# A change to a kernel

A Trainium2 kernel in raw Bass. Each change is traced through the code before it is run; then its result is given, and at the end why.

## The inputs

From the reference program:

~~~python
D_MODEL = 1024
BATCH = 1
SEQ = 1024
DEPTH = 1
DEC_BATCH = 1
DEC_SEQ = 32
PAST_LEN = 256
CHUNK = 64
HEAD_DIM = 64
A_HEADS = D_MODEL // (2 * HEAD_DIM)
A_KV_HEADS = max(1, A_HEADS // 4)
WINDOW = 128
A_PREV_CHUNKS = -(-WINDOW // CHUNK)
A_ROWS = A_PREV_CHUNKS * CHUNK
B_HEADS = D_MODEL // (2 * HEAD_DIM)
B_PREV_CHUNKS = 8
B_ROWS = B_PREV_CHUNKS * CHUNK
REL_CLIP = 128
ROT_DIM = HEAD_DIM // 4
ROPE_THETA = 500000.0
N_GROUPS = 4
EXPERTS_PER_GROUP = 8
TOP_K = 2
EXPERT_FF = D_MODEL // 4
RMS_EPS = 1e-6
MASK_VALUE = -1e30
A_Q = A_HEADS * HEAD_DIM
A_KV = A_KV_HEADS * HEAD_DIM
B_W = B_HEADS * HEAD_DIM
IN_SPLITS = (A_Q, A_Q + A_KV, A_Q + 2 * A_KV, A_Q + 2 * A_KV + B_W, A_Q + 2 * A_KV + 2 * B_W)
IN_WIDTH = A_Q + 2 * A_KV + 3 * B_W
MIX_WIDTH = A_Q + B_W
kernel_name = 'hymba_swa_sink_chunkband_hmoe_step'
~~~

The reference program's inputs, by name, type and shape:

~~~text
x_prompt: float32 [1, 1024, 1024]
x_sample: float32 [1, 32, 1024]
cache_a_k: float32 [1, 1, 128, 2, 64]
cache_a_v: float32 [1, 1, 128, 2, 64]
cache_b_k: float32 [1, 1, 256, 8, 64]
cache_b_v: float32 [1, 1, 256, 8, 64]
norm1: float32 [1, 1024]
w_in: float32 [1, 1024, 2304]
q_norm_a: float32 [1, 64]
k_norm_a: float32 [1, 64]
q_norm_b: float32 [1, 64]
k_norm_b: float32 [1, 64]
sinks_a: float32 [1, 8]
rel_bias_b: float32 [1, 8, 257]
out_norm_a: float32 [1, 512]
out_norm_b: float32 [1, 512]
w_out: float32 [1, 1024, 1024]
norm2: float32 [1, 1024]
w_router_group: float32 [1, 1024, 4]
b_router_group: float32 [1, 4]
w_router_expert: float32 [1, 4, 1024, 8]
b_router_expert: float32 [1, 4, 8]
w_gate: float32 [1, 4, 8, 1024, 256]
w_up: float32 [1, 4, 8, 1024, 256]
w_down: float32 [1, 4, 8, 256, 1024]
~~~

## The kernel

This version passes the check below. Parts that the changes do not touch are left out, as marked.

~~~python
import numpy as np
import concourse.bass as bass
from concourse import mybir
from contextlib import ExitStack
F32 = mybir.dt.float32
BF16 = mybir.dt.bfloat16
I32 = mybir.dt.int32
ALU = mybir.AluOpType
ACT = mybir.ActivationFunctionType
AXX = mybir.AxisListType.X
D = 1024
P = 128
KD = D // P
SEQ, DEC = 1024, 32
NT = SEQ // P + 1
ROWS = NT * P
HD = 64
HEADS = 8
CACHE_A, CACHE_B = 128, 256
EPS = 1e-6
ARENA = 53200
NG, NE, FF = 4, 32, 256
NR = NG + NE
UNIT = 32
CAP = 3 * UNIT
NSTEP = NE * CAP // P
NOVER = 24
RING = 6
KW = 5 * P
EW = 2 * KD * FF + 2 * D
W_PART = ((0, KD * FF), (KD * FF, 2 * KD * FF), (2 * KD * FF, EW))
FAR = 1 << 20
BIG = 1e30
CHUNK = (512, 256, 512, 512, 512)
Z_BANK = (0, 1, 2, 3, 1)
CHUNK_AT = (0, 4096, 6144, 10240, 14336)
TILE = (0, 1, 2, 3, 4, 5, 6, 8, 7)
PLACE = (0, 1, 2, 3, 4, 5, 6, 8, 7)
SAMPLE, LAST = NT - 2, NT - 1
EARLY = NT - 2
class Chain:
    def __init__(self, eng, sem):
        self.eng, self.sem, self.base, self.k, self.i, self.per = eng, sem, 0, 0, None, 0
    def enter(self, i, per):
        self.i, self.per, self.k, self.base = i, per, 0, self.base + self.k
    def leave(self, times):
        assert self.k == self.per, (self.k, self.per)
        self.base, self.k, self.i = self.base + times * self.per, 0, None
    def link(self, ins):
        ins.then_inc(self.sem, 1)
        self.k += 1
        v = self.base + self.k
        v = v if self.i is None else self.i * self.per + v
        self.eng.wait_ge(self.sem, v)
def tile_keys(t):
    if t == NT - 1:
        return ([(ROWS, CACHE_A), (SEQ, DEC)], [(ROWS, CACHE_B), (SEQ, DEC)])
    a, b = max(0, t - 1), max(0, t - 4)
    return ([(a * P, (t + 1 - a) * P)], [(b * P, (t + 1 - b) * P)])
def expert_of(s, q):
    return (4 * s + q) // 3
def experts_of(s):
    return sorted({expert_of(s, q) for q in range(4)})
def first_step(e):
    return 3 * e // 4
def last_step(e):
    return (3 * e + 2) // 4
def build(nc, d, o):
    ctx = ExitStack()
    with ctx:
        def sem(name):
            return ctx.enter_context(nc.semaphore(name))
        arena = ctx.enter_context(nc.sbuf_tensor("arena", [P, ARENA], F32))
        ps = ctx.enter_context(nc.psum_tensor("ps", [P, 8 * 512], F32))
        top = [0]
        def place(n, at=None):
            a = top[0] if at is None else at
            if at is None:
                top[0] += n
            assert a + n <= ARENA, (a, n)
            return arena[:, a:a + n]
# ... lines 82 to 112 left out
        KC = ROWS + CACHE_B
        ktb = place(4 * KC).rearrange("p (g c) -> p g c", g=4)
        KCA = ROWS + CACHE_A
# ... lines 116 to 161 left out
        def rt(n):
            return place(NT * n).rearrange("p (t c) -> p t c", t=NT)
        def pair():
            return place(NT * 2).rearrange("p (t k) -> p t k", k=2)
# ... lines 166 to 207 left out
        def bank(n, a=0, b=512):
            return ps[:, n * 512 + a:n * 512 + b]
        o_ps = bank(4, 3 * P, 4 * P)
        pv_ps = bank(7, 0, P)
        PT_BANK = (4, 5)
        def scores_at(m, r, width):
            if m == 0:
                return (640, 1024)[r]
            return 0 if r == 0 else 2048 - max(width, 512)
        h2d = nc.dram_tensor("h2_rows", [ROWS, D], F32).ap()
# ... lines 218 to 257 left out
        s_so = sem("mixer_squares_summed")
        s_og = sem("mixer_out_normed")
# ... lines 260 to 263 left out
        s_ppa = sem("sample_parts_copied")
        s_op = sem("out_projected")
        s_x2 = sem("residual_added")
        s_s2 = sem("residual_squares_summed")
# ... lines 268 to 328 left out
        C_TR = 5
        units = [(t, m, 2 * p + r) for t in range(NT) for p in range(4) for m in (0, 1) for r in range(2)]
        NU = len(units)
        NV = NU // 2
        def unit_info(u):
            t, m, h = units[u]
            segs = tile_keys(TILE[t])[m]
            tiles, c = [], 0
            for col, n in segs:
                for k in range(0, n, P):
                    tiles.append((c + k, (col + k) // P, min(P, n - k)))
                c += n
            return t, m, h, segs, tiles, c
        def stat_at(m, h):
            return h // 4 * 8 + m * 4 + h % 4
        FIRST_OUT = 15
        HALVES = ({14: 1, 15: 2, 16: 1, 17: 1, 18: 1, 19: 1, 20: 1}, {22: 1, 23: 2, 24: 1, 25: 1, 26: 1, 27: 1, 28: 1})
        HALVES_5 = ({14: 1, 15: 2, 16: 1, 17: 2, 18: 1, 19: 1}, {20: 1, 21: 1, 22: 1, 23: 2, 24: 1, 25: 1, 26: 1})
        HALVES_6 = ({12: 1, 13: 2, 14: 1, 15: 2, 16: 1, 17: 1}, {19: 1, 20: 1, 21: 2, 22: 1, 23: 2, 24: 1})
        def when(t):
            if t == SAMPLE:
                return dict(adds=(12, 14), squares=15, norm=16, turns=(4, 5, 9, 10), router=21, logits=None)
            if t == SAMPLE - 1:
                return dict(adds=(17, 24), squares=25, norm=26, turns=(4, 5, 14, 15), router=31, logits=33)
            if t == SAMPLE - 2:
                return dict(adds=(19, 26), squares=27, norm=28, turns=(4, 6, 15, 16), router=33, logits=41)
            if t == SAMPLE - 3:
                return dict(adds=(20, 28), squares=29, norm=30, turns=(4, 6, 16, 17), router=35, logits=43)
            return dict(adds=(20, 28), squares=29, norm=30, turns=(4, 6, 16, 18), router=37, logits=45)
        def weights_of(t, g):
            for n, at in enumerate(HALVES_6 if t == SAMPLE - 1 else HALVES_5 if t == SAMPLE - 2 else HALVES):
                n0 = 0
                for s, count in at.items():
                    if s == g:
                        return n, n0, n0 + count
                    n0 += count
            return None
        def turn_of(v):
            for t in range(LAST):
                i = v - 8 * (t + 1)
                turns = when(t)["turns"]
                if i in turns:
                    return turns.index(i) // 2, t, turns.index(i) % 2
            return None
        def pt_of(u):
            _, m, h = units[u]
            return (pt_a, pt_b)[m][:, h % 2]
        def first_bias(t, m):
            t = TILE[t]
            if t == NT - 1:
                return 0 if m == 0 else 2 * P
            return ((1 - min(t, 1)) if m == 0 else (4 - min(t, 4))) * P
        def pieces(do, u):
            for t in (u // 16 - 3, u // 16 - 2, u // 16 - 1):
                if 0 <= t < LAST:
                    do(t, u - 16 * (t + 1))
        block = ctx.enter_context(nc.Block())
        @block.sync
        def _(sp_):
            def load_x(t, j):
                sp_.dma_start(xt[:, j], d["xT"][t]).then_inc(s_xt[j], 16)
                sp_.dma_start(xr[:, j], d["x"][t]).then_inc(s_xr[j], 16)
# ... lines 391 to 423 left out
            def store_rows(t):
                sp_.wait_ge(s_x2, 2 * (t + 1))
                sp_.dma_start(o["y"][TILE[t] * P:(TILE[t] + 1) * P, :], row[:, t]).then_inc(s_x2o, 16)
                sp_.wait_ge(s_h2, t + 1)
                sp_.dma_start(h2d[TILE[t] * P:(TILE[t] + 1) * P, :], h2[:, t % 2]).then_inc(s_h2o[t % 2], 16)
# ... lines 429 to 433 left out
            def load_expert(e):
                if e >= RING:
                    sp_.wait_ge(s_y, 2 * (last_step(e - RING) + 1))
                for part, (c0, c1) in enumerate(W_PART):
                    sp_.dma_start(ring[e % RING][:, c0:c1], d["wexp"][e, :, c0:c1]).then_inc(s_w[e % RING][part], 16)
            for t in range(NT):
                if t >= 2:
# ... lines 441 to 449 left out
            for e in range(1, 5):
                load_expert(e)
            sp_.wait_ge(s_op, 2 * NT)
            for e in range(5, NE):
                load_expert(e)
# ... lines 455 to 469 left out
            def scale_x(wait, j):
                pool.wait_ge(s_xt[j], wait)
                nc.gpsimd.tensor_tensor(xt[:, j], xt[:, j], gain, ALU.mult).then_inc(s_xg, 1)
# ... lines 473 to 493 left out
            def gather(s):
                pool.indirect_dma_start(
                    out=xg[:, s % 3], out_offset=None, in_=h2d,
                    in_offset=bass.IndirectOffsetOnAxis(ap=slot_token[:, s:s + 1], axis=0),
                    bounds_check=row_bound, oob_is_err=False).then_inc(s_g[s % 3], 16)
            def scatter(s):
                pool.wait_ge(s_ya, s + 1)
                pool.wait_ge(s_yv, s + 1)
                if s >= 2:
                    pool.wait_ge(s_add[s % 2], 16 * (s // 2))
                pool.indirect_dma_start(
                    out=o["y"], out_offset=bass.IndirectOffsetOnAxis(ap=slot_token[:, s:s + 1], axis=0),
                    in_=yb[:, (s + 2) % 3], in_offset=None, bounds_check=row_bound,
                    oob_is_err=False, compute_op=ALU.add).then_inc(s_add[s % 2], 16)
# ... lines 508 to 550 left out
        def _(act):
# ... lines 552 to 570 left out
            def rstd(out, ms):
                chain.link(nc.scalar.activation(out, ms, ACT.Ln, bias=eps))
                return nc.scalar.activation(out, out, ACT.Exp, scale=-0.5)
            def square_x(wait, sq1, j):
                act.wait_ge(s_xr[j], wait)
                nc.scalar.activation(xr[:, j], xr[:, j], ACT.Square, scale=D ** -0.5,
                                     accum_out=ssx[:, j:j + 1]).then_inc(s_ssx, 5)
                act.wait_ge(s_ssx, sq1)
                rstd(rsx[:, j:j + 1], ssx[:, j:j + 1]).then_inc(s_rsx, 1)
            def part_out(c):
                for q in range(4):
                    act.wait_ge(s_zq[q], c + 1)
                if c >= 2:
                    act.wait_ge(s_z, 5 * (NT - 1) + c)
                nc.scalar.activation(parts[:, c % 2, 0:CHUNK[c]], bank(5 + c % 2, 0, CHUNK[c]), ACT.Copy).then_inc(s_zpc, 1)
            def heads_rstd(m, t1):
                act.wait_ge(s_ssq[m], t1)
                h0, h1 = ((0, 10), (10, 26))[m]
                rstd(rs26[:, h0:h1], ss26[:, h0:h1]).then_inc(s_rsq[m], 1)
            def chunks_out(t5, t4, t1, tt, j):
# ... lines 591 to 594 left out
                for c, dst in enumerate((z[:, j, 0:512], None, z[:, j, 640:1152], z[:, j, 1152:1664], vbt)):
                    if isinstance(tt, int) and tt == NT - 1:
                        for n in ((0, 1) if c == 0 else (c + 1,)):
                            if n < 5:
# ... lines 599 to 608 left out
            def transposes_out(t4, tt, col):
                act.wait_ge(s_tr, t4 + C_TR + 1)
                q = qt[:, PLACE[tt], 0:4, :] if isinstance(tt, int) else qt[:, bass.ds(tt, 1), 0:4, :].rearrange("p a g c -> p (a g) c")
                nc.scalar.activation(q, bank(5).rearrange("p (g c) -> p g c", g=4), ACT.Copy,
                                     scale=HD ** -0.5).then_inc(s_tea, 1)
                act.wait_ge(s_tr, t4 + C_TR + 3)
                nc.scalar.activation(ktb[:, :, bass.ds(col, P)], bank(6).rearrange("p (g c) -> p g c", g=4),
                                     ACT.Copy).then_inc(s_tea, 1)
            square_x(16, 6, 0)
            chunks_out(0, C_TR - 4, 1, 0, 0)
            act.dma_start(sum_a, d["sum4"]).then_inc(s_suma, 16)
            act.dma_start(maska, d["maska"]).then_inc(s_mask, 16)
            act.dma_start(maskb, d["maskb"]).then_inc(s_mask, 16)
            act.dma_start(ktb[:, :, ROWS:], d["ckb"]).then_inc(s_cache, 16)
            act.dma_start(kta[:, ROWS:], d["cka"]).then_inc(s_cache, 16)
            act.dma_start(vb[:, NT:, :], d["cvb"]).then_inc(s_cache, 16)
            act.dma_start(va[:, NT, :], d["cva"]).then_inc(s_cache, 16)
            def two_tiles(i):
                for j in range(2):
                    square_x(i * 16 + (16 if j == 0 else 32), i * 10 + (5 * j + 11), 1 - j)
                    chunks_out(i * 10 + 5 * (j + 1), i * 8 + (4 * j + C_TR), i * 2 + (j + 2), i * 2 + (j + 1), 1 - j)
                    transposes_out(i * 8 + 4 * j, i * 2 + j, i * 256 + j * P)
            with act.Fori(0, 3) as i:
                chain.enter(i, 6)
                two_tiles(i)
                chain.leave(3)
            two_tiles(3)
            transposes_out(4 * (NT - 1), NT - 1, (NT - 1) * P)
            def pair_out(v):
                if not 0 <= v < NV:
                    return
                for x in s_pv:
                    act.wait_ge(x, v + 1)
                if v >= 2:
                    act.wait_ge(s_ob, v - 1)
                nc.scalar.activation(outt[:, v % 2], pv_ps, ACT.Copy).then_inc(s_ott, 1)
            def copy_pt(u):
                if not 0 <= u < NU:
                    return
                _, _, _, _, tiles, _ = unit_info(u)
                cut = (len(tiles) + 1) // 2
                act.wait_ge(s_pt, u + 1)
                rest = tiles[cut:]
                if not rest:
                    act.sem_inc(s_pta, 1)
                    return
                if u >= 4:
                    act.wait_ge(s_pv[u % 2], u // 2 - 1)
                c0 = 0
                full = [x for x in rest if x[2] == P]
                ins = None
                if full:
                    c0 = len(full) * P
                    ins = nc.scalar.activation(pt_of(u)[:, cut * P:cut * P + c0], bank(5, 0, c0), ACT.Copy)
                if len(full) < len(rest):
                    n = rest[-1][2]
                    ins = nc.scalar.activation(pt_of(u)[0:n, cut * P + c0:cut * P + c0 + P], bank(5, c0, c0 + P)[0:n], ACT.Copy)
                ins.then_inc(s_pta, 1)
            def probs(u):
                if u >= NU:
                    return
                t, m, h, segs, tiles, width = unit_info(u)
                act.wait_ge(s_sp, u + 1)
                c = stat_at(m, h)
                shift = negm[:, t % 2, c:c + 1]
                nc.scalar.activation(sp[:, u % 4, 0:width], sp[:, u % 4, 0:width], ACT.Exp, scale=-1.0,
                                     bias=shift, accum_out=psum_e[:, t % 2, c:c + 1]).then_inc(s_p, 1)
                if m == 0:
                    if t >= 1:
                        act.wait_ge(s_on, u // 2 - 7)
                    nc.scalar.activation(esink[:, h:h + 1], sinks[:, h:h + 1], ACT.Exp, bias=shift).then_inc(s_es, 1)
            def squares_out(t):
                act.wait_ge(s_on, 8 * (t + 1))
                if t >= 1:
                    act.wait_ge(s_og, 2 * t)
                for m in range(2):
                    ins = nc.scalar.activation(junk[:, 512 * m:512 * m + 512], row[:, t, 512 * m:512 * m + 512], ACT.Square,
                                               scale=512 ** -0.5, accum_out=sso[:, m:m + 1])
                chain.link(ins)
                rstd(rso, sso).then_inc(s_so, 1)
            def act_pieces(t, g):
                if t == SAMPLE and g in (11, 13):
                    n = (g - 11) // 2
                    for q in range(4):
                        act.wait_ge(s_pq[q], n + 1)
                    nc.scalar.activation(junk[:, 512 * n:512 * n + 512], bank(6), ACT.Copy).then_inc(s_ppa, 1)
                if g == when(t)["squares"]:
                    act.wait_ge(s_x2, 2 * (t + 1))
                    chain.link(nc.scalar.activation(junk, row[:, t], ACT.Square, scale=D ** -0.5, accum_out=ss2))
                    rstd(rs2, ss2).then_inc(s_s2, 1)
            def turned_out(v):
                turn = turn_of(v)
                if turn is None:
                    return
                kind, t, half = turn
                made, done = ((s_t1, s_ota), (s_t2, s_h2a))[kind]
                act.wait_ge(made, 2 * t + half + 1)
                if kind == 0 and half == 0 and t >= 2:
                    for r in range(2):
                        act.wait_ge(s_r[r], t - 1)
                nc.scalar.activation(turned[t % 2][:, 4 * half:4 * half + 4], bank(5).rearrange("p (g c) -> p g c", g=4),
                                     ACT.Copy).then_inc(done, 1)
            probs(0)
            probs(1)
            for v in range(NV + 3):
                pair_out(v - 3)
                copy_pt(2 * v - 2)
                turned_out(v)
                probs(2 * v + 2)
                if v % 8 == 3 and v >= 8:
                    squares_out(v // 8 - 1)
                pieces(act_pieces, 2 * v)
                copy_pt(2 * v - 1)
                probs(2 * v + 3)
                pieces(act_pieces, 2 * v + 1)
            def choice_exps(n):
                t0, t1 = ((0, EARLY), (EARLY, NT))[n]
                act.wait_ge(s_gx, n + 1)
                nc.scalar.activation(gex[:, t0:t1], gex[:, t0:t1], ACT.Exp).then_inc(s_gxe, 1)
            def second_exps(n):
                t0, t1 = ((0, EARLY), (EARLY, NT))[n]
                act.wait_ge(s_v12, n + 1)
                nc.scalar.activation(e12[:, t0:t1], e12[:, t0:t1], ACT.Exp).then_inc(s_v12e, 1)
            squares_out(LAST)
            act.wait_ge(s_t1, 2 * LAST + 1)
            for r in range(2):
                act.wait_ge(s_r[r], LAST - 1)
            nc.scalar.activation(turned[LAST % 2][:, 0:4], bank(6).rearrange("p (g c) -> p g c", g=4), ACT.Copy).then_inc(s_ota, 1)
            choice_exps(0)
            second_exps(0)
            act.wait_ge(s_x2, 2 * NT)
            chain.link(nc.scalar.activation(turned[SAMPLE % 2].rearrange("p k c -> p (k c)"), row[:, LAST], ACT.Square, scale=D ** -0.5,
                                            accum_out=ss2))
            rstd(rs2, ss2).then_inc(s_s2, 1)
            act.dma_start(o["y"][TILE[LAST] * P:(TILE[LAST] + 1) * P, :], row[:, LAST]).then_inc(s_x2o, 16)
            act.wait_ge(s_t2, 2 * LAST + 1)
            nc.scalar.activation(turned[LAST % 2][:, 0:4], bank(6).rearrange("p (g c) -> p g c", g=4), ACT.Copy).then_inc(s_h2a, 1)
            act.wait_ge(s_h2, NT)
            act.dma_start(h2d[TILE[LAST] * P:(TILE[LAST] + 1) * P, :], h2[:, LAST % 2]).then_inc(s_h2o[LAST % 2], 16)
            choice_exps(1)
            second_exps(1)
            nc.scalar.preload_act_table(ACT.Silu)
            def rows_t_out(s):
                act.wait_ge(s_bx, s + 1)
                nc.scalar.activation(xgt[:, s % 2, 0:4], bank(2).rearrange("p (g c) -> p g c", g=4), ACT.Copy).then_inc(s_xa, 1)
            def expert_out(s):
                act.wait_ge(s_y, 2 * s + 1)
                if s == 0:
                    act.wait_ge(s_x2o, 16 * NT)
                if s == 1:
                    act.wait_ge(s_h, 3)
                if s >= 3:
                    act.wait_ge(s_add[(s - 3) % 2], 16 * ((s - 3) // 2 + 1))
                nc.scalar.activation(yb[:, (s + 2) % 3, 0:512], bank(5), ACT.Copy).then_inc(s_ya, 1)
            rows_t_out(0)
            for s in range(NSTEP):
                act.wait_ge(s_gu, s + 1)
                if s >= 2:
                    act.wait_ge(s_h, s - 1)
                nc.scalar.activation(sil[:, s % 2], bank(s % 2, 0, FF), ACT.Silu).then_inc(s_sil, 1)
                if s == 0:
                    rows_t_out(1)
                if s >= 1:
                    expert_out(s - 1)
                if s + 2 < NSTEP:
                    rows_t_out(s + 2)
                act.wait_ge(s_ht, s + 1)
                nc.scalar.activation(hdt[:, s % 2], bank(4, 0, FF).rearrange("p (f c) -> p f c", f=2),
                                     ACT.Copy).then_inc(s_hta, 1)
            expert_out(NSTEP - 1)
            act.sem_inc(v_ya, 1)
            act.wait_ge(s_oslot, 1)
            nov = act.value_load(ctl[0:1, NOVER:NOVER + 1], min_val=0, max_val=NOVER)
            with act.If(nov > 0):
                for j in range(2):
                    act.wait_ge(s_add[j], 16 * NSTEP // 2)
                with act.Fori(0, NOVER) as i:
                    with act.If(i < nov):
                        act.wait_ge(v_bx, i + 2)
                        nc.scalar.activation(xgt[:, 0, 0:4], bank(2).rearrange("p (g c) -> p g c", g=4), ACT.Copy).then_inc(v_xa, 1)
                        act.wait_ge(v_gu, i + 1)
                        nc.scalar.activation(sil[:, 0], bank(0, 0, FF), ACT.Silu).then_inc(v_sil, 1)
                        act.wait_ge(v_ht, i + 1)
                        nc.scalar.activation(hdt[:, 0], bank(4, 0, FF).rearrange("p (f c) -> p f c", f=2), ACT.Copy).then_inc(v_hta, 1)
                        act.wait_ge(v_y, i * 2 + 3)
                        act.wait_ge(v_done, i + 1)
                        nc.scalar.activation(yb[:, 0, 0:512], bank(5), ACT.Copy).then_inc(v_ya, 1)
                act.sem_inc(v_left, 1)
        @block.vector
        def _(dve):
            chain = Chain(dve, s_dve)
            link = chain.link
            dve.sem_inc(s_tev, 2)
            dve.wait_ge(s_const, 16 * 5)
            def norm_z(t5, tt, t1, j):
                zj = z[:, j]
                zh = zj.rearrange("p (h c) -> p h c", c=HD)
                sqh = sq.rearrange("p (h c) -> p h c", c=HD)
                def scaled(m, gains):
                    h0, h1 = ((0, 10), (10, 26))[m]
                    part = slice(h0 * HD, h1 * HD)
                    dve.wait_ge(s_zev, t5 + (2, 4)[m] + 5)
                    link(nc.vector.tensor_tensor(sq[:, part], zj[:, part], zj[:, part], ALU.mult))
                    link(nc.vector.tensor_reduce(ss26[:, h0:h1], sqh[:, h0:h1], AXX, ALU.add))
                    nc.vector.tensor_scalar(ss26[:, h0:h1], ss26[:, h0:h1], 1.0 / HD, None, ALU.mult).then_inc(s_ssq[m], 1)
                    dve.wait_ge(s_rsq[m], t1)
                    link(nc.vector.tensor_tensor(sqh[:, h0:h1], zh[:, h0:h1],
                                                 rs26[:, h0:h1].unsqueeze(2).broadcast_to([P, h1 - h0, HD]), ALU.mult))
                    for a, (i0, i1) in gains:
                        ins = nc.vector.tensor_tensor(zh[:, i0:i1], sqh[:, i0:i1],
                                                      g64[:, a:a + 1, :].broadcast_to([P, i1 - i0, HD]), ALU.mult)
                    return ins
                link(scaled(0, ((0, (0, 8)), (1, (8, 10)))))
                rp = rope[:, tt, :] if isinstance(tt, int) else rope[:, bass.ds(tt, 1), :].rearrange("p a c -> p (a c)")
                cos = rp[:, 0:8].unsqueeze(1).broadcast_to([P, 10, 8])
                sin = rp[:, 8:16].unsqueeze(1).broadcast_to([P, 10, 8])
                x1, x2 = zh[:, 0:10, 0:8], zh[:, 0:10, 8:16]
                tmp = sqh[:, 0:10]
                nc.vector.tensor_tensor(tmp[:, :, 0:8], x1, cos, ALU.mult)
                nc.vector.tensor_tensor(tmp[:, :, 8:16], x2, sin, ALU.mult)
                nc.vector.tensor_tensor(tmp[:, :, 16:24], x2, cos, ALU.mult)
                link(nc.vector.tensor_tensor(tmp[:, :, 24:32], x1, sin, ALU.mult))
                nc.vector.tensor_tensor(x1, tmp[:, :, 0:8], tmp[:, :, 8:16], ALU.subtract)
                nc.vector.tensor_tensor(x2, tmp[:, :, 16:24], tmp[:, :, 24:32], ALU.add).then_inc(s_zna, 1)
                scaled(1, ((2, (10, 18)), (3, (18, 26)))).then_inc(s_zn, 1)
            def transposes_out(t4, tt, col):
                dve.wait_ge(s_tr, t4 + C_TR + 2)
                nc.vector.tensor_copy(kta[:, bass.ds(col, P)], bank(4, 0, P)).then_inc(s_tev, 1)
                dve.wait_ge(s_tr, t4 + C_TR + 4)
                q = qt[:, PLACE[tt], 4:8, :] if isinstance(tt, int) else qt[:, bass.ds(tt, 1), 4:8, :].rearrange("p a g c -> p (a g) c")
                nc.vector.tensor_scalar(q, bank(7).rearrange("p (g c) -> p g c", g=4), HD ** -0.5, None,
                                        ALU.mult).then_inc(s_tev, 1)
            norm_z(0, 0, 1, 0)
            def two_tiles(i):
                for j in range(2):
                    norm_z(i * 10 + 5 * (j + 1), i * 2 + (j + 1), i * 2 + (j + 2), 1 - j)
                    transposes_out(i * 8 + 4 * j, i * 2 + j, i * 256 + j * P)
# ... lines 846 to 852 left out
            def copy_pt(u):
                if not 0 <= u < NU:
                    return
                _, _, _, _, tiles, _ = unit_info(u)
                cut = (len(tiles) + 1) // 2
                dve.wait_ge(s_pt, u + 1)
                if u >= 4:
                    dve.wait_ge(s_pv[u % 2], u // 2 - 1)
                assert all(x[2] == P for x in tiles[:cut])
                nc.vector.tensor_copy(pt_of(u)[:, 0:cut * P], bank(4, 0, cut * P)).then_inc(s_ptv, 1)
# ... lines 863 to 881 left out
            def norm_out(t):
                dve.wait_ge(s_so, t + 1)
                if t == 0:
                    dve.wait_ge(s_cload, 16 * 5)
                for m in range(2):
                    part = row[:, t, 512 * m:512 * m + 512]
                    nc.vector.scalar_tensor_tensor(part, part, rso[:, m:m + 1], g_o[:, 512 * m:512 * m + 512],
                                                   ALU.mult, ALU.mult).then_inc(s_og, 1)
            def residual(t, n, b):
                dve.wait_ge(s_op, 2 * t + n + 1)
                if n == 0:
                    dve.wait_ge(s_xc[t % 2], 16 * (t // 2 + 1))
                nc.vector.tensor_tensor(row[:, t, 512 * n:512 * n + 512], bank(b),
                                        xc[:, t % 2, 512 * n:512 * n + 512], ALU.add).then_inc(s_x2, 1)
            def logits_t_out(t):
                if t == 0:
                    dve.wait_ge(s_rm, 1)
                for r in range(2):
                    dve.wait_ge(s_r[r], t + 1)
                for r in range(2):
                    ins = nc.vector.tensor_copy(lt[r * HD:r * HD + NR], bank(6, 0, P)[r * HD:r * HD + NR])
                ins.then_inc(s_lt, 1)
            def logits_out(t):
                dve.wait_ge(s_lg, t + 1)
                nc.vector.tensor_tensor(logits[:, t], bank(6, 256, 256 + NR), rbias, ALU.add).then_inc(s_rv, 1)
            def dve_pieces(t, g):
                adds = when(t)["adds"]
                if g in adds:
                    residual(t, adds.index(g), 6)
                if g == when(t)["norm"]:
                    dve.wait_ge(s_s2, t + 1)
                    if t >= 2:
                        dve.wait_ge(s_h2o[t % 2], 16 * (t // 2))
                        dve.wait_ge(s_t2, 2 * (t - 1))
                    nc.vector.scalar_tensor_tensor(h2[:, t % 2], row[:, t], rs2, g2, ALU.mult, ALU.mult).then_inc(s_h2, 1)
            def dve_logits(t, g):
                if g == when(t)["router"]:
                    logits_t_out(t)
                if g == when(t)["logits"]:
                    logits_out(t)
            def biased(u):
# ... lines 923 to 925 left out
                c = stat_at(m, h)
                if t == 0 and m == 1:
                    dve.wait_ge(s_bm, h + 1)
                dve.wait_ge(s_qk[u % 2], u // 2 + 1)
# ... lines 930 to 941 left out
            for v in range(NV + 3):
# ... lines 943 to 947 left out
                biased(2 * v + 3)
                if v % 8 == 3 and v >= 8:
                    norm_out(v // 8 - 1)
                pieces(dve_pieces, 2 * v + 1)
# ... lines 952 to 954 left out
            def wide(x, n):
                return x.broadcast_to([P, x.shape[1], n])
            def top_one(values, best, scratch, at, hot, iota, n):
                link(red(best, values, AXX, ALU.max))
                link(tt_(scratch, values, wide(best, n), ALU.is_lt))
                link(ts_(scratch, scratch, 1000.0, None, ALU.mult))
                link(tt_(scratch, scratch, iota, ALU.add))
                link(red(at, scratch, AXX, ALU.min))
                link(tt_(hot, iota, wide(at, n), ALU.is_equal))
            def choose_group(t0, t1):
                dve.wait_ge(s_rv, t1)
                n = t1 - t0
                logit, gmx_, geq_, idx_, goh_, gex_, m32_ = (x[:, t0:t1] for x in (logits, gmx, geq, idx, goh, gex, m32))
                gl, el = logit[:, :, 0:NG], logit[:, :, NG:NR]
                top_one(gl, gmx_, geq_, idx_, goh_, c_iota[:, 0:NG].unsqueeze(1).broadcast_to([P, n, NG]), NG)
                tt_(gex_, gl, wide(gmx_, NG), ALU.subtract).then_inc(s_gx, 1)
                link(ts_(geq_, goh_, BIG, -BIG, ALU.mult, ALU.add))
                e4 = el.rearrange("p t (e g) -> p t e g", g=NG)
                m4 = m32_.rearrange("p t (e g) -> p t e g", g=NG)
                link(tt_(m4, e4, goh_.unsqueeze(2).broadcast_to([P, n, 8, NG]), ALU.mult))
                link(tt_(m4, m4, geq_.unsqueeze(2).broadcast_to([P, n, 8, NG]), ALU.add))
            def choose_first(t0, t1):
                m32_, v1_, eq_, idx_, oh1_, m2_ = (x[:, t0:t1] for x in (m32, v1, eq, idx1, oh1, m2))
                top_one(m32_, v1_, eq_, idx_, oh1_, c_iota.unsqueeze(1).broadcast_to([P, t1 - t0, NE]), NE)
                link(ts_(m2_, oh1_, -2 * BIG, None, ALU.mult))
                link(tt_(m2_, m2_, m32_, ALU.add))
            def choose_second(t0, t1):
                v1_, eq_, idx_, oh1_, m2_, v2_, oh2_, e12_ = (x[:, t0:t1] for x in (v1, eq, idx2, oh1, m2, v2, oh2, e12))
                top_one(m2_, v2_, eq_, idx_, oh2_, c_iota.unsqueeze(1).broadcast_to([P, t1 - t0, NE]), NE)
                tt_(e12_, v2_, v1_, ALU.subtract).then_inc(s_v12, 1)
                link(tt_(eq_, oh1_, oh2_, ALU.add))
                tt_(mb[:, t0:t1], eq_, wide(c_valid[:, t0:t1].unsqueeze(2), NE), ALU.mult).then_inc(s_mb, 1)
# ... lines 987 to 1000 left out
            def rows_and_blocks(t0, t1):
                slots_, sloti_, slotr_, slotb_, rf, bf = (x[:, t0:t1] for x in (slots, sloti, slotr, slotb, slotrf, slotbf))
                link(nc.vector.tensor_copy(sloti_, slots_))
                ts_(slotr_, sloti_, P - 1, None, ALU.bitwise_and)
                link(ts_(slotb_, sloti_, 7, None, ALU.logical_shift_right))
                nc.vector.tensor_copy(rf, slotr_)
                link(nc.vector.tensor_copy(bf, slotb_))
            def find_slots(t0, t1):
                dve.wait_ge(s_cum, 1 if t0 == 0 else 2)
                pos = ps[:, 0:NT * NE].rearrange("p (t c) -> p t c", t=NT)[:, t0:t1]
                slots_, rank_, base_ = (x[:, t0:t1] for x in (slots, rank, base))
                for k, (oh, hit) in enumerate(((oh1, eq), (oh2, m2))):
                    link(tt_(hit[:, t0:t1], oh[:, t0:t1], pos, ALU.mult))
                    link(red(rank_[:, :, k:k + 1], hit[:, t0:t1], AXX, ALU.add))
                link(ts_(slots_, rank_, CAP - 0.5, float(FAR), ALU.is_gt, ALU.mult))
                link(tt_(slots_, slots_, rank_, ALU.add))
                link(tt_(slots_, slots_, base_, ALU.add))
                rows_and_blocks(t0, t1)
            def pairs(x, n0, n1, c):
                return x.rearrange("p t k -> p (t k)")[:, n0:n1].unsqueeze(2).broadcast_to([P, n1 - n0, c])
            def row_masks(n0, n1, row_):
                return tt_(row_, pairs(slotrf, n0, n1, P), c_row.unsqueeze(1).broadcast_to([P, n1 - n0, P]), ALU.is_equal)
            def block_masks(n0, n1, block_, hot, done):
                link(tt_(hot, pairs(slotbf, n0, n1, NSTEP), c_block.unsqueeze(1).broadcast_to([P, n1 - n0, NSTEP]), ALU.is_equal))
                tt_(block_[:, :, 0], hot, pairs(c_token, n0, n1, NSTEP), ALU.mult)
                tt_(block_[:, :, 1], hot, pairs(w12, n0, n1, NSTEP), ALU.mult).then_inc(done, 1)
# ... lines 1027 to 1059 left out
            def count_blocks():
                link(tt_(cmp8, cntv.unsqueeze(2).broadcast_to([P, NE, 8]),
                         c_steps.unsqueeze(1).broadcast_to([P, NE, 8]), ALU.is_gt))
                link(red(nblk, cmp8, AXX, ALU.add))
                link(nc.vector.tensor_copy(incl, nblk))
                for n, (a, b) in enumerate(((incl, incl2), (incl2, incl), (incl, incl2), (incl2, incl), (incl, incl2))):
                    k = 1 << n
                    nc.vector.tensor_copy(b[:, 0:k], a[:, 0:k])
                    link(tt_(b[:, k:NE], a[:, k:NE], a[:, 0:NE - k], ALU.add))
                link(tt_(excl, incl2, nblk, ALU.subtract))
                link(ts_(cmpb, incl2, c_part, None, ALU.is_le))
                red(bexp, cmpb, AXX, ALU.add).then_inc(s_bx1, 1)
# ... lines 1072 to 1085 left out
            def rows_t_out(s):
                dve.wait_ge(s_bx, s + 1)
                nc.vector.tensor_copy(xgt[:, s % 2, 4:8], bank(3).rearrange("p (g c) -> p g c", g=4)).then_inc(s_xv, 1)
            def expert_out(s):
                dve.wait_ge(s_y, 2 * s + 2)
                if s == 0:
                    dve.wait_ge(s_x2o, 16 * NT)
                if s >= 3:
                    dve.wait_ge(s_add[(s - 3) % 2], 16 * ((s - 3) // 2 + 1))
                nc.vector.tensor_copy(yb[:, (s + 2) % 3, 512:1024], bank(6)).then_inc(s_yv, 1)
# ... lines 1096 to 1137 left out
        def _(pe):
# ... lines 1139 to 1142 left out
            pe.sem_inc(v_bx, 1)
            def keep_busy(n, b=2):
                for _ in range(n):
                    mm(bank(b, 0, P), ident, ident, start=True, stop=True)
            def project(t5, t1, j, first=False):
                pe.wait_ge(s_xg, t1)
                for c in range(5):
# ... lines 1150 to 1152 left out
                    for k in range(KD):
                        if first and c == 0 and k == KD // 2:
                            pe.wait_ge(s_win0b, 16)
                        a = CHUNK_AT[c] + k * CHUNK[c]
# ... lines 1157 to 1163 left out
                def parts_of(c):
                    if c >= 2:
                        pe.wait_ge(s_zpc, c - 1)
                    for k in range(KD):
                        a, q = CHUNK_AT[c] + k * CHUNK[c], k % 4 * DEC
                        ins = mm(bank(5 + c % 2, 0, CHUNK[c])[q:q + DEC], xt[:, 0, k, 0:DEC], w_in[:, a:a + CHUNK[c]],
                                 start=(k < 4), stop=(k >= 4), tile_position=(0, q))
                        if k >= 4:
                            ins.then_inc(s_zq[k - 4], 1)
                def sum_of(c):
                    pe.wait_ge(s_zpc, c + 1)
                    pe.wait_ge(s_zev, 5 * (NT - 1) + {1: 5, 4: 7}.get(c, c + 1))
                    mm(bank(Z_BANK[c], 0, CHUNK[c]), sum_a, parts[:, c % 2, 0:CHUNK[c]], start=True, stop=True).then_inc(s_z, 1)
# ... lines 1177 to 1181 left out
            def transposes(t2, t1, j):
                pe.wait_ge(s_zna, t1)
                for c0, n, bk, at, freed, v in ((0, 4, 5, 0, s_tea, 1), (512, 1, 4, 0, s_tev, 1),
                                                (1152, 4, 6, 0, s_tea, 2), (640, 4, 7, 0, s_tev, 2)):
                    if c0 == 1152:
                        pe.wait_ge(s_zn, t1)
                    pe.wait_ge(freed, t2 + v)
                    for g in range(n):
                        ins = nc.tensor.transpose(bank(bk, at + g * P, at + g * P + P), z[:, j, c0 + g * P:c0 + g * P + P], ident)
                    ins.then_inc(s_tr, 1)
            project(0, 1, 0, first=True)
# ... lines 1193 to 1201 left out
            pe.wait_ge(s_zev, 5 * (NT - 1) + 3 + 5)
            keep_busy(14)
            transposes(2 * (NT - 1), NT, 0)
            keep_busy(6)
            def scores(v):
                if v >= NV:
# ... lines 1208 to 1221 left out
                for i in range(len(runs)):
                    for r in range(2):
                        a = r * HD
                        if r == 1 and width > 512:
                            c, step, col = ((P, 512, segs[0][0] + P), (0, P, segs[0][0]))[i]
                        else:
# ... lines 1228 to 1264 left out
            def pair_back(v):
                if not 0 <= v < NV:
                    return
                pe.wait_ge(s_ott, v + 1)
                pe.wait_ge(s_ptv, min(2 * v + 5, NU))
                if v >= 1:
                    pe.wait_ge(s_on, v)
                nc.tensor.transpose(o_ps, outt[:, v % 2], ident).then_inc(s_ob, 1)
            def turn_h2(t, half, b):
                for c in range(4):
                    k = 4 * half + c
                    ins = nc.tensor.transpose(bank(b, c * P, c * P + P), h2[:, t % 2, k * P:k * P + P], ident)
                ins.then_inc(s_t2, 1)
# ... lines 1278 to 1282 left out
                    pe.wait_ge(s_h2a, 2 * t + 2)
                if t < SAMPLE:
                    pe.wait_ge(s_x2, 2 * t + (4 if t == SAMPLE - 1 else 3))
                elif t == SAMPLE:
                    pe.wait_ge(s_rv, t)
                for c in range(KD):
                    r = c % 2
                    ins = mm(bank(6, 0, P)[r * HD:r * HD + NR], wr[:, c], turned[t % 2][:, c], start=(c < 2), stop=(c >= KD - 2),
                             tile_position=(0, r * HD))
                    if c >= KD - 2:
                        ins.then_inc(s_r[r], 1)
            def turn_logits(t):
                pe.wait_ge(s_lt, t + 1)
                if t < SAMPLE - 1:
                    pe.wait_ge(s_x2, 2 * t + 4)
                pe.wait_ge(s_rm, 2)
                mm(bank(6, 256, 256 + NR), lt, sum_r, start=True, stop=True).then_inc(s_lg, 1)
            def pe_pieces(t, g):
                if t == SAMPLE and g in (11, 13):
                    n = (g - 11) // 2
                    if n == 0:
                        pe.wait_ge(s_ota, 2 * t + 2)
                        pe.wait_ge(s_x2, 2 * t)
                        pe.wait_ge(s_rv, t - 1)
                    else:
                        pe.wait_ge(s_x2, 2 * t + 1)
                    for c in range(KD):
                        q = c % 4 * DEC
                        ins = mm(bank(6)[q:q + DEC], turned[t % 2][:, c, 0:DEC], w_out[:, c, 512 * n:512 * n + 512],
                                 start=(c < 4), stop=(c >= 4), tile_position=(0, q))
                        if c >= 4:
                            ins.then_inc(s_pq[c - 4], 1)
                if t == SAMPLE and g in (12, 14):
                    n = (g - 12) // 2
                    pe.wait_ge(s_ppa, n + 1)
                    mm(bank(6), sum_c, junk[:, 512 * n:512 * n + 512], start=True, stop=True).then_inc(s_op, 1)
                part = None if t == SAMPLE else weights_of(t, g)
                if part is not None:
                    n, c0, c1 = part
                    if n == 0 and c0 == 0:
                        pe.wait_ge(s_cload, 16 * 5)
                        pe.wait_ge(s_ota, 2 * t + 2)
                        if t >= 1:
                            pe.wait_ge(s_x2, 2 * t)
                        if t >= 2:
                            pe.wait_ge(s_rv, t - 1)
                    if n == 1 and c0 == 0:
                        pe.wait_ge(s_x2, 2 * t + 1)
                        if t >= 1:
                            pe.wait_ge(s_lt, t)
                    for c in range(c0, c1):
                        ins = mm(bank(6), turned[t % 2][:, c], w_out[:, c, 512 * n:512 * n + 512], start=(c == 0), stop=(c == KD - 1))
                    if c1 == KD:
                        ins.then_inc(s_op, 1)
            def route_pieces(t, g):
                if g == when(t)["router"]:
                    router(t)
                if g == when(t)["logits"]:
                    turn_logits(t)
            def turn_rows(v):
                turn = turn_of(v)
                if turn is None:
                    return
                kind, t, half = turn
                pe.wait_ge(s_pta, min(2 * v - 1, NU))
                if half == 0:
                    pe.wait_ge((s_og, s_h2)[kind], (2 * (t + 1), t + 1)[kind])
                else:
                    pe.wait_ge((s_ota, s_h2a)[kind], 2 * t + 1)
                if kind == 1:
                    turn_h2(t, half, 5)
                    return
                for c in range(4):
                    k = 4 * half + c
                    ins = nc.tensor.transpose(bank(5, c * P, c * P + P), row[:, t, k * P:k * P + P], ident)
                ins.then_inc(s_t1, 1)
            def rows_turned(v):
                turn = turn_of(v)
                if turn is not None:
                    kind, t, half = turn
                    pe.wait_ge((s_ota, s_h2a)[kind], 2 * t + half + 1)
            pe.wait_ge(s_cache, 16 * 4)
            pe.wait_ge(s_zev, 5 * NT + 5)
            scores(0)
            for v in range(NV + 3):
                if v == 1:
                    pe.wait_ge(s_tea, 2 + 2 * NT)
                    pe.wait_ge(s_tev, 2 + 2 * NT)
                transpose_probs(2 * v - 2)
                scores(v + 1)
                turn_rows(v)
                pieces(pe_pieces, 2 * v)
                pair_back(v - 3)
                rows_turned(v)
                transpose_probs(2 * v - 1)
                pieces(pe_pieces, 2 * v + 1)
                values(v - 2)
                pieces(route_pieces, 2 * v)
                pieces(route_pieces, 2 * v + 1)
                if 1 <= v < FIRST_OUT:
                    keep_busy(14 if v == 11 else 5 - v // 4, 6)
            turn_logits(SAMPLE)
            keep_busy(16)
            pe.wait_ge(s_og, 2 * NT)
            pe.wait_ge(s_rv, LAST)
            for half in range(2):
                for c in range(4):
                    k = 4 * half + c
                    ins = nc.tensor.transpose(bank(6 + half, c * P, c * P + P), row[:, LAST, k * P:k * P + P], ident)
                ins.then_inc(s_t1, 1)
            keep_busy(3)
            pe.wait_ge(s_ota, 2 * LAST + 1)
            pe.wait_ge(s_otv, 1)
            def last_out(n):
                for c in range(KD):
                    ins = mm(bank(6 + n), turned[LAST % 2][:, c], w_out[:, c, 512 * n:512 * n + 512], start=(c == 0), stop=(c == KD - 1))
                ins.then_inc(s_op, 1)
            def positions(t0, t1):
                for t in range(t0, t1):
                    for s in range(t + 1):
                        ins = mm(ps[:, t * NE:t * NE + NE], tri if s == t else ones, mb[:, s], start=(s == 0), stop=(s == t))
                return ins
            last_out(0)
            pe.wait_ge(s_mb, 1)
            positions(0, EARLY).then_inc(s_cum, 1)
            last_out(1)
            keep_busy(17)
            pe.wait_ge(s_h2, NT)
            for half in range(2):
                turn_h2(LAST, half, 6 + half)
            keep_busy(3)
            router(LAST)
            keep_busy(2)
            turn_logits(LAST)
            pe.wait_ge(s_in, 1)
            for n in range(2 * EARLY):
                mm(bank(1, 0, 2 * NSTEP), in_row[:, n], in_block[:, n].rearrange("p a c -> p (a c)"), start=(n == 0), stop=False)
            keep_busy(17)
            pe.wait_ge(s_mb, 2)
            pe.wait_ge(s_rv, NT)
            positions(EARLY, NT)
            for s in range(NT):
                ins = mm(ps[:, NT * NE:NT * NE + NE], ones, mb[:, s], start=(s == 0), stop=(s == NT - 1))
            ins.then_inc(s_cum, 1)
            keep_busy(12)
            pe.wait_ge(s_in, 2)
            for n in range(4):
                ins = mm(bank(1, 0, 2 * NSTEP), late_row[:, n], late_block[:, n].rearrange("p a c -> p (a c)"),
                         start=False, stop=(n == 3))
            ins.then_inc(s_tab, 1)
            keep_busy(20)
            pe.wait_ge(s_slot, 1)
            def rows_t(s):
                pe.wait_ge(s_g[s % 3], 16 * (s // 3 + 1))
                if s >= 1:
                    pe.wait_ge(s_xa, s)
                    pe.wait_ge(s_xv, s)
                for g in range(8):
                    ins = nc.tensor.transpose(bank(2 + g // 4, g % 4 * P, g % 4 * P + P), xg[:, s % 3, g * P:g * P + P], ident)
                ins.then_inc(s_bx, 1)
            def gate_up(s):
                pe.wait_ge(s_xa, s + 1)
                pe.wait_ge(s_xv, s + 1)
                if s >= 2:
                    pe.wait_ge(s_h, s - 1)
                for k in range(KD):
                    if k % 4 == 0:
                        for e in experts_of(s):
                            if first_step(e) == s:
                                pe.wait_ge(s_w[e % RING][k // 4], 16 * (e // RING + 1))
                    for q in range(4):
                        u = q * UNIT
                        ins = mm(bank(s % 2)[u:u + UNIT], xgt[:, s % 2, k, u:u + UNIT],
                                 ring[expert_of(s, q) % RING][:, k * 512:(k + 1) * 512],
                                 start=(k == 0), stop=(k == KD - 1), tile_position=(0, u))
                ins.then_inc(s_gu, 1)
            def down(s):
                pe.wait_ge(s_hta, s + 1)
                if s >= 1:
                    pe.wait_ge(s_ya, s)
                    pe.wait_ge(s_yv, s)
                for e in experts_of(s):
                    if first_step(e) == s:
                        pe.wait_ge(s_w[e % RING][2], 16 * (e // RING + 1))
                for f in range(2):
                    for n in range(2):
                        a = 2 * KD * FF + f * D + n * 512
                        for q in range(4):
                            u = q * UNIT
                            ins = mm(bank(5 + n)[u:u + UNIT], hdt[:, s % 2, f, u:u + UNIT],
                                     ring[expert_of(s, q) % RING][:, a:a + 512],
                                     start=(f == 0), stop=(f == 1), tile_position=(0, u))
                        if f == 1:
                            ins.then_inc(s_y, 1)
            def hidden_t(s):
                pe.wait_ge(s_h, s + 1)
                for f in range(2):
                    ins = nc.tensor.transpose(bank(4, f * P, f * P + P), hd[:, s % 2, f * P:f * P + P], ident)
                ins.then_inc(s_ht, 1)
            rows_t(0)
            for s in range(NSTEP):
                gate_up(s)
                if s == 0:
                    rows_t(1)
                if s >= 1:
                    down(s - 1)
                if s + 2 < NSTEP:
                    rows_t(s + 2)
                hidden_t(s)
                if s == 0:
                    pe.wait_ge(s_bx1, 1)
                    mm(ps[0:1, 7 * 512:7 * 512 + P], bexp, ident, start=True, stop=True).then_inc(s_bx2, 1)
                if s in (3, 4):
                    pe.wait_ge(s_oin, s - 2)
                    for n in range(NT):
                        ins = mm(bank(7, 0, 2 * NOVER), over_row[:, n], over_block[:, n].rearrange("p a c -> p (a c)"),
                                 start=(s == 3 and n == 0), stop=(s == 4 and n == NT - 1))
                    ins.then_inc(s_otab, 1)
            down(NSTEP - 1)
            pe.wait_ge(s_ctl, 1)
            nov = pe.value_load(ctl[0:1, NOVER:NOVER + 1], min_val=0, max_val=NOVER)
            with pe.If(nov > 0):
                with pe.Fori(0, NOVER) as i:
                    with pe.If(i < nov):
                        pe.wait_ge(v_g, i * 16 + 16)
                        for g in range(8):
# ... lines 1509 to 1530 left out
INS = ["xT", "x", "w_in", "g1", "ident", "g64", "rope", "sinks", "rbias", "ckb", "cka", "cvb", "cva", "bias", "maskb",
       "maska", "g_o", "w_out", "g2", "wr", "steps", "block", "iota", "valid", "far", "token", "row", "part", "sum4",
       "tri", "ones", "wexp"]
OUTS = {"y": [ROWS, D], "ka_p": [P, P], "va_p": [P, P], "kb_p": [P, 4, 512], "vb_p": [P, 4, 512],
        "ka_s": [P, DEC], "va_s": [DEC, P], "kb_s": [P, 4, DEC], "vb_s": [DEC, 512]}
def kernel(**inputs):
# ... lines 1537 to 1541 left out
    L = {}
# ... lines 1543 to 1602 left out
    for name in INS:
        arr = np.ascontiguousarray(L[name])
        arrays["in_" + name] = arr
        d[name] = nc.dram_tensor("in_" + name, arr.shape, mybir.dt.from_np(arr.dtype), kind="ExternalInput").ap()
    for name, shape in OUTS.items():
        o[name] = nc.dram_tensor("out_" + name, shape, F32, kind="ExternalOutput").ap()
# ... lines 1609 to 1611 left out
    def keys_b(k, n):
        return np.ascontiguousarray(k.transpose(2, 1, 0)).reshape(1, 1, n, 8, HD)
# ... lines 1614 to 1619 left out
~~~

## The check

Each version is built for the chip and then run in the instruction-level simulator with its race detector on. The run must end, and the outputs must be finite and agree with the reference within bounds. A version can fail by a data race, a semaphore race, a deadlock, NaN or inf, wrong values, a read of memory that it has not written, or a refusal by the build. The simulator fills memory that was never written with NaN and refuses most reads of bytes that still belong to an earlier tile.

## Change 1, to the kernel above

~~~diff
--- before.py
+++ after.py
@@ -715,12 +715,12 @@
                 copy_pt(2 * v - 2)
                 turned_out(v)
                 probs(2 * v + 2)
-                if v % 8 == 3 and v >= 8:
-                    squares_out(v // 8 - 1)
                 pieces(act_pieces, 2 * v)
                 copy_pt(2 * v - 1)
                 probs(2 * v + 3)
                 pieces(act_pieces, 2 * v + 1)
+                if v % 8 == 2 and v >= 8:
+                    squares_out(v // 8 - 1)
             def choice_exps(n):
                 t0, t1 = ((0, EARLY), (EARLY, NT))[n]
                 act.wait_ge(s_gx, n + 1)
@@ -1380,7 +1380,7 @@
                 pieces(route_pieces, 2 * v)
                 pieces(route_pieces, 2 * v + 1)
                 if 1 <= v < FIRST_OUT:
-                    keep_busy(14 if v == 11 else 5 - v // 4, 6)
+                    keep_busy(6 if v == 11 else 5 - v // 4, 6)
             turn_logits(SAMPLE)
             keep_busy(16)
             pe.wait_ge(s_og, 2 * NT)
@@ -1393,19 +1393,20 @@
             keep_busy(3)
             pe.wait_ge(s_ota, 2 * LAST + 1)
             pe.wait_ge(s_otv, 1)
-            def last_out(n):
-                for c in range(KD):
+            def last_out(n, c0=0, c1=KD):
+                for c in range(c0, c1):
                     ins = mm(bank(6 + n), turned[LAST % 2][:, c], w_out[:, c, 512 * n:512 * n + 512], start=(c == 0), stop=(c == KD - 1))
-                ins.then_inc(s_op, 1)
+                return ins
             def positions(t0, t1):
                 for t in range(t0, t1):
                     for s in range(t + 1):
                         ins = mm(ps[:, t * NE:t * NE + NE], tri if s == t else ones, mb[:, s], start=(s == 0), stop=(s == t))
                 return ins
-            last_out(0)
+            last_out(0).then_inc(s_op, 1)
+            last_out(1, 0, 4)
             pe.wait_ge(s_mb, 1)
             positions(0, EARLY).then_inc(s_cum, 1)
-            last_out(1)
+            last_out(1, 4, KD).then_inc(s_op, 1)
             keep_busy(17)
             pe.wait_ge(s_h2, NT)
             for half in range(2):
~~~

### Trace

1. The diff, hunk by hunk.
 - ScalarE loop: `squares_out(v // 8 - 1)` moves from mid-iteration with `v % 8 == 3` to the end of the iteration with `v % 8 == 2`. It touches `junk`, `row`, `sso`, `rso`, `s_on`, `s_og`, `s_so` and the ScalarE chain.
 - TensorE loop: the `v == 11` dummy matmul count into bank 6 goes from 14 to 6.
 - TensorE tail: `last_out` takes a range of `c` and returns its last instruction. The n=1 half is split: c=0..3 runs before the `s_mb` wait and `positions`, c=4..7 after. It touches banks 6, 7 and 0 and `s_op`.

2. Can the earlier place of the squares deadlock? First trip: v=10 gives `squares_out(0)`, which waits `s_on` 8, the count after pair 7. ScalarE issues `pair_out(7)` at the head of v=10. TensorE's `pair_back(v - 3)` is pair 7 in the same iteration; it waits `s_ott` 8, `s_ptv` 19 and `s_on` 7. `s_ptv` 19 is VectorE's copy of u=18. The increments of `s_on` sit in the omitted `divide`. TensorE's `pair_back(8)`, in its v=11, itself waits `s_on` 8, and the loop length NV + 3 fits a division of pair v-3 in iteration v. ScalarE work at v=10 (`probs(22)`, `copy_pt(18)`, `copy_pt(19)`, `probs(23)`) now precedes the wait, so the printed inputs of that chain are issued. No printed wait leads to ScalarE's v=11, so no cycle appears.

3. Does moving the squares disturb `sso`, `rso` or `junk` on an ordinary trip? Middle trip: v=42 gives t=4, waiting `s_on` 40 and `s_og` 8. `norm_out(3)` adds the seventh and eighth `s_og` increments, so the previous reader of `rso` has finished. `junk` is also read by TensorE for the sample at g=12 and 14, v=70 and 71. The squares of t=7 run at v=66, before ScalarE rewrites `junk` for those parts at g=11 and 13 (v=69, 70), and the `chain.link` wait in `squares_out` covers them. The sample's residual squares at g=15 wait `s_x2` 16, which follows the projections that read `junk`. These trips hold.

4. Which values of v satisfy each condition? There are 9 tiles × 16 units: NU = 144, NV = 72, and `range(NV + 3)` runs v = 0..74.
 - Before: `v % 8 == 3` with v >= 8 gives 11, 19, ..., 67, that is t = 0..7. The next, 75, is outside the range.
 - After: `v % 8 == 2` with v >= 8 gives 10, 18, ..., 66, 74. The trip v=74 is inside the range and gives 74 // 8 - 1 = 8, which is LAST.
 Below the loop the line `squares_out(LAST)` is still there. ScalarE therefore runs `squares_out(8)` twice.

5. Does a wait make the second call harmless? Both calls execute `act.wait_ge(s_on, 8 * (t + 1))`, i.e. 72, and `act.wait_ge(s_og, 2 * t)`, i.e. 16. The first call passes once pair 71 is divided and `norm_out(7)` has finished. It squares `row[:, 8]`, writes `sso`, links, writes `rso` through `rstd(rso, sso)` and increments `s_so` to 9. For the second call both semaphores already stand at their targets. Only ScalarE's own chain lies between, and `choice_exps` comes later, so nothing waits for VectorE.

6. What does VectorE do meanwhile? `norm_out(8)` waits `s_so` at t + 1 = 9. VectorE's printed loop keeps `v % 8 == 3` and reaches only t=7, and the call for t=8 must be in the omitted tail: TensorE waits `s_og` at 2 * NT = 18, two above what t=0..7 supply. The printed body of `norm_out` executes `scalar_tensor_tensor(part, part, rso[:, m:m + 1], ...)` twice, reading `rso` and overwriting both halves of `row[:, 8]` in place. It is released by the ninth `s_so`, which comes from the first call.

7. Are those accesses ordered against the second call? The second call's two Square activations read `row[:, 8, 0:512]` and `row[:, 8, 512:1024]`; its `Ln` and `Exp` write `rso`. VectorE writes the same row and reads the same `rso` after `s_so` 9. The second call waits only `s_og` 16, not 18, and VectorE waits 9, not 10. Neither side waits for the other. The Trainium skill says that each engine has its own instruction stream and that engines synchronize only through semaphores. This is an unordered read against write on `row[:, 8]`, and an unordered write against read on `rso`. The overlap arises on every run, whatever the routing.

8. Does an earlier semaphore fault come with it? The two increments to `s_so`, 9 and 10, come from one engine, the second behind linked waits. The threshold 9 is met by the first alone, since the second cannot precede it. The chain counts only its own links outside the loop, so a second call adds matching counts. No hang follows.

9. Do fewer dummy matmuls remove an ordering? `keep_busy(6, 6)` writes bank 6 columns 0..127 with `start=True` and increments nothing, so no wait depended on the count. Bank 6's next real use starts its own group. Closed.

10. Is bank 7 free for the early half of `last_out(1)`? TensorE earlier transposed the second half of row LAST into bank 7. `pe.wait_ge(s_otv, 1)` still precedes all three `last_out` calls, as the matching `s_ota` wait does for bank 6. The first half, c=0..3, starts the group with `start=True`, and c=7 stops it. Between them `positions(0, EARLY)` writes columns up to 7 × 32 = 224, inside bank 0. The Trainium skill puts the clearing of written bits at one 2 KiB bank times the quadrants written, so bank 7's partial sum survives. `s_op` is incremented once per n, after c=7, so its totals stay 2 * NT.

11. Weighing: the tail split and the shorter filler close. The shifted remainder admits v=74, so the last tile's squares run in the loop and again after it, and the second pass is unordered with VectorE's in-place normalisation released by the first. Wrong scales for the last tile are a possible consequence, but the unordered accesses are there on every schedule and should be reported first. The forecast is a data race on `row[:, 8]` or `rso`. What stays unseen is the omitted call of `norm_out(LAST)`, which the `s_og` total requires.

Verdict before the run: it fails with a data race (chance of passing: 4 in 100).

### Result

The version failed with a data race.

~~~text
RaceCondition: Single-core race (core 0)
WRITE(arena) without proper synchronization with prior op READ(arena) which is Activation instruction #669, but this WRITE is only synchronized with Activation instructions through #668.
Prior Instruction I-2264 : ACT Activation wait:S[mixer_out_normed]>=16 out=[dt.float32@arena_set+51981:[[53200, 128], [1, 512]], dt.float32@arena_set+1057:[[53200, 128], [1, 1]]] in=[dt.float32@arena_set+9417:[[53200, 128], [1, 512]], 0, 0.04419417382415922, 0] func=ActivationFunctionType.Square 
Current Instruction I-4428 : DVE TensorScalarPtr wait:S[mixer_squares_summed]>=9 out=[dt.float32@arena_set+9417:[[53200, 128], [1, 512]]] in=[dt.float32@arena_set+9417:[[53200, 128], [1, 512]], dt.float32@arena_set+1059:[[53200, 128], [1, 1]], dt.float32@arena_set+49353:[[53200, 128], [1, 512]]] op0=AluOpType.mult reverse0=False op1=AluOpType.mult reverse1=False apply_transpose=False is_tensor_scalar_addr=False is_scalar_tensor_tensor=True is_tensor_tensor_scan=False negate_second_output=False  update:S[mixer_out_normed]++1
~~~

## Trying a fix

Steps 4 to 7 found it. The message's write is `norm_out(8)` on `row[:, 8, 0:512]` (arena 9417), released by `s_so` 9 after Activation #668; the read, #669, is the repeated call's first Square. Bounding the loop leaves the tail line as the only call for LAST.

~~~diff
--- before.py
+++ after.py
@@ -720,5 +720,5 @@
                 probs(2 * v + 3)
                 pieces(act_pieces, 2 * v + 1)
-                if v % 8 == 2 and v >= 8:
+                if v % 8 == 2 and 8 <= v < NV:
                     squares_out(v // 8 - 1)
             def choice_exps(n):
~~~

With NV = 72 the loop calls `squares_out` at v = 10, 18, ..., 66, for t = 0 to 7, and the tail calls it once for t = 8. `s_so` then ends at 9, and no Square or `rstd` of that tile follows the release of `norm_out(8)`. The earlier place and the split of `last_out(1)` stay. The risk left is a later fault in the tail that this race hid; banks 6, 7 and 0 and the `s_op` total recount cleanly. Chance of passing: 94 in 100.

The patched version passed the check.

The pass confirms that one squares pass for LAST removes the reported race; the patched version was not run on a chip. The sentence that no Square or `rstd` of that tile follows the release of `norm_out(8)` is too wide: the tail still squares `row[:, LAST]` for the residual and calls `rstd(rs2, ss2)`, but only after `act.wait_ge(s_x2, 2 * NT)`; what no longer follows is a second `squares_out(LAST)`. The patch cures the fault and adds no wait. It gives up nothing of the change: the trip dropped, v = 74, ended the last iteration, so the call below the loop stands at the same place in ScalarE's order. The filler count and the `last_out(1)` split passed only together with it, so neither is proven alone.

## Why change 1 failed

The rule is the checker's message, resting on the Trainium skill's statement that engines synchronize only through semaphores: a wait gives order only after the work that its count covers. VectorE's wait for `s_so` 9 does not cover the second pass, and the second pass's waits for 72 and 16 do not cover `norm_out(8)`. Before the change, the remainder 3 protected these lines, since its next value, 75, lay outside the loop.

On a chip the race is real: the second pass also rewrites `rso`, which VectorE reads for its second half. Whether that write would come early enough to spoil values is not run, so harm is unclear.

The trace in hindsight. The forecast was right and for the real cause. Step 4 decided it, by listing the admitted trips against the loop's end; steps 5 to 7 gave the missing order.

One phrase overclaims. Step 7: "The overlap arises on every run". The true fact is that the lack of order holds on every run; an overlap in time is shown by no line. Recounted and found right: 72 and 16 for the waits, 9 and 10 for `s_so`, 18 for `s_og`, 224 columns.

Step 6 inferred VectorE's call for LAST, which lies in left-out lines, from the printed wait on `s_og`, and the message's VectorE write confirms it. Step 2 leaned on the unseen `divide`. The `rso` race in step 7 is not named by the message; the patched version has no second pass to cause it.

To carry over. When a loop guard's remainder is shifted, list every trip it admits up to the loop's last index, and compare that list with any call after the loop that handled the final case.
